# A change to a kernel

A Trainium2 kernel in raw Bass. Each change is traced through the code before it is run; then its result is given, and at the end why.

## The inputs

From the reference program:

~~~python
D_MODEL = 1024
BATCH = 1
SEQ = 512
DEPTH = 2
CHUNK = 64
N_META = 16
N_A_LAYERS = DEPTH // 2
N_B_LAYERS = DEPTH - N_A_LAYERS
D_RNN = 3 * D_MODEL // 2
N_LRU_BLOCKS = 16
LRU_BLOCK = D_RNN // N_LRU_BLOCKS
LRU_C = 8.0
CONV_A_WIDTH = 4
N_FOX_HEADS = 16
FOX_HEAD_DIM = D_MODEL // N_FOX_HEADS
Q_BLOCK = 128
D_FF = ((8 * D_MODEL // 3 + 255) // 256) * 256
CONV_F_WIDTH = 3
DN_ALPHA = (2 * DEPTH) ** 0.25
DN_BETA = (8 * DEPTH) ** -0.25
LN_EPS = 1e-5
SSD_D_INNER = D_MODEL
SSD_HEADDIM = 64
SSD_HEADS = SSD_D_INNER // SSD_HEADDIM
SSD_GROUPS = 2
SSD_STATE = 128
SSD_CONV = 5
SSD_CHUNK = 128
MLSTM_D = D_MODEL
MLSTM_HEADS = 8
MLSTM_HEADDIM = MLSTM_D // MLSTM_HEADS
MLSTM_CHUNK = 128
GLA_HEADS = 4
GLA_DK = D_MODEL // 2
GLA_DV = D_MODEL
GLA_HEAD_DK = GLA_DK // GLA_HEADS
GLA_HEAD_DV = GLA_DV // GLA_HEADS
GLA_RANK = 16
GLA_TAU = 16.0
GLA_CHUNK = 64
FFN_DIM = 11 * D_MODEL // 4
FFN_CONV = 3
NORM_EPS = 1e-6
SSD_XBC = SSD_D_INNER + 2 * SSD_GROUPS * SSD_STATE
def setup_inputs(seed=0):
    out = dict(first_inputs(seed))
    for name, value in second_inputs(seed + 1).items():
        if name != "x":
            out[name + "_2"] = value
    return out
def setup_inputs(seed=0):
    import zlib
    import numpy as np
    out = dict(_drawn_inputs(seed))
    spreads = {}
    factors = {'a_b_r': 25.186, 'a_b_i': 8.0, 'ab_ig_bias_2': 8.0}
    for name, (base, spread) in spreads.items():
        noise = np.random.default_rng([zlib.crc32(name.encode()), seed]).standard_normal(out[name].shape)
        drawn = base * np.exp(spread * noise) if base else spread * noise
        out[name] = jnp.asarray(drawn.astype(out[name].dtype))
    for name, factor in factors.items():
        out[name] = (out[name] * factor).astype(out[name].dtype)
    return out
~~~

## The kernel

This version passes the check below. Parts that the changes do not touch are left out, as marked.

~~~python
from contextlib import ExitStack
import concourse.bass as bass
from concourse import mybir
import numpy as np
F32 = mybir.dt.float32
ALU = mybir.AluOpType
ACT = mybir.ActivationFunctionType
AXX = mybir.AxisListType.X
ds = bass.ds
P = 128
D = 1024
KD = D // P
# ... lines 13 to 15 left out
T2 = SEQ
# ... lines 17 to 20 left out
NF = DFF // P
# ... lines 22 to 28 left out
for _name, _count in [("lru", 32), ("lru_out", 16), ("ffn0", 68), ("fox_f", 1), ("fox", 32), ("fox_out", 8), ("ffn1", 68),
# ... lines 30 to 36 left out
for _name, _count in [("a_conv", 12 * 5), ("a_br", 12), ("a_bi", 12), ("a_lam", 12), ("fox_fb", 1),
                      ("ln1_g", 16), ("ln1_b", 16), ("ln2_g", 16), ("ln2_b", 16), ("norm_g", 64),
                      ("ffn0", 8 * NF), ("ffn1", 8 * NF), ("ffn2", 8 * NF), ("ffn3", 8 * NF),
# ... lines 40 to 50 left out
for _name, _up, _ks in [("lru_out", 0, (8, 4)), ("ffn0", 11, (8, 8, 6)), ("fox_out", 0, (8,)), ("ffn1", 11, (8, 8, 6)),
# ... lines 52 to 74 left out
def build(nc, x_t, units, cols, gate_w2, out):
    ctx = ExitStack()
    with ctx:
# ... lines 78 to 82 left out
        Z = sb("stream", [P, KD, T1])
        A = sb("acts", [P, NF, T1])
# ... lines 85 to 88 left out
        MEANW = sb("mean_weights", [P, 3, P])
# ... lines 90 to 92 left out
        NORM_MU = sb("norm_mu", [P, T1])
        NORM_R = sb("norm_r", [P, T1])
        SMALL = sb("small", [P, 192])
        SCR = sb("scratch", [P, 20200])
        PS = ctx.enter_context(nc.psum_tensor("psum", [P, 8, 512], F32))
        PSF = PS[:, :, :].rearrange("p b c -> p (b c)")
        SQ_AT = 0
        def scratch(at, *shape):
            n = int(np.prod(shape))
            v = SCR[:, at:at + n]
            if len(shape) == 2:
                v = v.rearrange("p (a b) -> p a b", a=shape[0])
            if len(shape) == 3:
                v = v.rearrange("p (a b c) -> p a b c", a=shape[0], b=shape[1])
            return v
        def ps_tile(bank, T, rows=P):
            return PS[0:rows, bank:bank + 2, 0:HALF] if T == T1 else PS[0:rows, bank, 0:T]
        def sv(ap, T):
            return ap.rearrange("p (h t) -> p h t", h=2) if T == T1 else ap
        def parts(T):
            return [(0, 0, HALF), (1, HALF, HALF)] if T == T1 else [(0, 0, T)]
        def col(name, k=0, rows=P):
            if isinstance(k, int):
                return PAR[0:rows, COLS[name] + k:COLS[name] + k + 1]
            return PAR[0:rows, ds(k + COLS[name], 1)]
        w_full = [sem(f"w_full{b}") for b in range(SLOTS)]
        w_started = sem("w_started")
        tile_full = sem("tile_full")
        tile_free = sem("tile_free")
        loaded = sem("loaded")
        x_loaded = [sem(f"x_loaded{q}") for q in range(4)]
        w2_loaded = sem("w2_loaded")
        consts_ready = sem("consts_ready")
        out_done = sem("out_done")
        s_dve = sem("dve_chain")
        s_act = sem("act_chain")
        s_pool = sem("pool_chain")
        setup_lam = sem("setup_lam")
        setup_lam_act = sem("setup_lam_act")
        lam_ready = sem("lam_ready")
        sems = {}
        def S(name):
            if name not in sems:
                sems[name] = sem(name)
            return sems[name]
# ... lines 138 to 144 stand in the diff
        def when(name, what, n):
            order = FFNS if what in ("pad", "tap", "conv", "gelu", "act") else SUMMED if what == "sqsum" else NORMS
            return shared(what, name), n + PER[what] * order.index(name) + (what in ("conv", "act"))
        def credit(eng, *names):
            for name in names:
                eng.sem_inc(S(name), 1)
        def at_k(name, what):
            return shared(what, name), lambda k: when(name, what, k + 1)[1]
        q_tb, q_sb, q_st = scratch(5296, 8, 4, HALF), scratch(13744, 8, 4, P), scratch(17840, 8, HALF)
        q_product = S("quad_product")
        q_weight = S("quad_weight")
        q_moving = S("quad_moving")
        q_copied = S("quad_copied")
        q_added = S("quad_added")
        def combo(chunk, n, h):
            return q_tb[:, 4 * (chunk % 2) + n - 1, 0:h, :]
        def weight(q, n):
            return q_sb[:, 4 * q + n - 1, :, :]
        def kept(q, n, H):
            return q_st[:, 4 * q + n - 1, 0:H]
        def quad_bank(q, p, H):
            return PS[:, 3 * q + BANK_OF[p], 0:H]
        def product_done(i, b, p, q, before=0):
            return i * 14 + (14 * (b + 1 - before) + POS[p, q] + 1)
        def weight_ready(i, b, n, q):
            return i * 8 + (8 * b + 4 * q + n)
        def copy_done(i, b, n, q, before=0):
            return i * 8 + (8 * (b + 1 - before) + 2 * (n - 1) + q + 1)
        def add_done(i, b, what, q, before=0):
# ... lines 174 to 178 left out
        def z_ready(name, k):
            last = CHUNK_LAST[CHUNKS[out_of(name)] + {"lru": 1, "fox": 0, "mix": 1, "gla": 0}.get(name, 3)]
            return add_done(0, last - 1 + k // 4, "12", (k // 2) % 2)
# ... lines 182 to 200 left out
        for name, count in [("lru", 48), ("lru_out", 0), ("ffn0", 0), ("fox_f", 1), ("fox", 32), ("fox_out", 0), ("ffn1", 0),
# ... lines 202 to 220 left out
        def fox_pe(pe, unit, buffer_free, gemm, gemm_tokens, h):
            pe.wait_ge(tile_free, BUFS + TILES["fox_f"])
            s = unit(UNITS["fox_f"], 0, 0, 0)
            gemm(2 * (TILES["fox_f"] % 4), [(s, 0, KD)], h, T1, 0, 16, ready=lambda k: when("ffn0", "x", k + 1)).then_inc(tile_full, 1)
# ... lines 225 to 297 left out
        def fox_act(act, c, full):
            full("fox_f", 0, 0, 0)
            nc.scalar.activation(sv(fx_x[0:16, :], T1), ps_tile(2 * (TILES["fox_f"] % 4), T1, 16), ACT.Identity,
                                 bias=col("fox_fb", 0, 16)).then_inc(tile_free, 1)
            act.wait_ge(S("fx_abs"), 1)
            c(nc.scalar.activation(fx_e[0:16, :], fx_ab[0:16, :], ACT.Exp, scale=-1.0))
            nc.scalar.activation(fx_ab[0:16, :], fx_e[0:16, :], ACT.Ln, bias=SMALL[0:16, 182:183]).then_inc(S("fx_ln"), 1)
            bank = lambda j: FX_BANK[j]
            act.wait_ge(S("fx_zero"), 1)
            with act.Fori(0, KD) as i:
                act.wait_ge(S("fx_out"), i * 5 + 1)
                full("fox", i, 4, 0)
                for hh in range(2):
                    half = slice(64 * hh, 64 * hh + 64)
                    q = nc.scalar.activation(sv(fx_q[half, hh, :], T1), PS[half, bank(0):bank(0) + 2, 0:HALF], ACT.Copy, scale=0.125)
                q.then_inc(tile_free, 1)
                full("fox", i, 4, 1)
                for hh in range(2):
                    half = slice(64 * hh, 64 * hh + 64)
                    k = nc.scalar.activation(sv(fx_k[half, hh, :], T1), PS[half, bank(1):bank(1) + 2, 0:HALF], ACT.Copy)
                k.then_inc(tile_free, 1)
                full("fox", i, 4, 2)
                nc.scalar.activation(fx_v[0:META, 0, :], PS[0:META, bank(2) + 1, 0:P], ACT.Copy)
                nc.scalar.activation(fx_v[:, 1:5, :], PS[:, bank(2), :].rearrange("p (a b) -> p a b", a=4), ACT.Copy).then_inc(tile_free, 1)
                def scaled(n):
# ... lines 323 to 327 left out
                    nc.scalar.activation(fx_o[0:qn, 64 * hh:64 * hh + 64], PS[0:qn, 2, 64 * hh:64 * hh + 64], ACT.Copy,
                                         scale=fx_rs[0:qn, n % 4:n % 4 + 1]).then_inc(S("fx_on"), 1)
                for n, (ch, hh) in enumerate(STEPS):
# ... lines 331 to 336 left out
                    nc.scalar.activation(fx_p[0:qn, n % 2, 0:ke], PSF[0:qn, base:base + ke], ACT.Exp, bias=fx_nm[0:qn, n % 2:n % 2 + 1],
                                         accum_out=fx_sum[0:qn, n % 2:n % 2 + 1]).then_inc(S("fx_exp"), 1)
                    if n == 0:
                        full("fox", i, 4, 3)
                        nc.scalar.activation(sv(fx_sg, T1), ps_tile(bank(3), T1), ACT.Sigmoid).then_inc(tile_free, 1)
# ... lines 342 to 345 left out
        def fox_dve(dve, c):
            v = nc.vector
            c(v.memset(NORM_MU[:, :], 1.0))
# ... lines 349 to 361 left out
            c(v.tensor_tensor_scan(fx_c[0:16, :], NORM_MU[0:16, :], x, 0.0, ALU.mult, ALU.add))
            c(v.tensor_scalar(fx_nc[0:16, :], fx_c[0:16, :], -1.0, None, ALU.mult))
            with dve.Fori(0, KD) as i:
# ... lines 365 to 369 left out
                def output(ch):
                    qs, qn = CH[ch]
                    dve.wait_ge(S("fx_ot"), i * 5 + (ch + 1))
                    v.tensor_tensor(A[:, i, qs:qs + qn], PS[:, 3, 0:qn], fx_sg[:, qs:qs + qn], ALU.mult).then_inc(S("fx_out"), 1)
# ... lines 374 to 410 left out
        sd_sel = SMALL[:, 120:136]
        SD_PICK = A[:, :, :].rearrange("p n t -> p (n t)")[0:48, 16 * T1:16 * T1 + 2048].rearrange("p (h c) -> p h c", h=16)
        row_g, row_m = (A[0:48, q, 0:T2] for q in (20, 21))
# ... lines 414 to 434 left out
        def ssd_pe(pe, unit, buffer_free, gemm, gemm_tokens, h):
# ... lines 436 to 438 left out
            for j in range(NC4):
                for k in range(KD):
                    if j == 0:
                        pe.wait_ge(*when("mixin", "x", k + 1))
# ... lines 443 to 451 left out
            def turn_x(k):
# ... lines 453 to 457 left out
                for j in range(NC4):
                    mm = nc.tensor.transpose(PS[:, 7 - k % 2, P * j:P * j + P], A[:, k, P * j:P * j + P], ID[:, :])
# ... lines 460 to 587 left out
            for g in range(2):
                for k in range(4):
# ... lines 590 to 592 left out
                    mm = nc.tensor.matmul(PS[:, 6 + g, :], MEANW[:, 1, :], sd_sq[4 * g + k], start=(k == 0), stop=(k == 3))
                mm.then_inc(S("sd_ms"), 1)
            pe.wait_ge(S("sd_std"), 2)
        def ssd_act(act, c, full):
# ... lines 597 to 599 left out
            a.activation(mx_raw, PS[:, TILES["ssd_pre"] % 2, 0:256], ACT.Copy).then_inc(tile_free, 1)
            act.wait_ge(S("mx_abs"), 1)
            a.activation(mx_e, mx_ab, ACT.Exp, scale=-1.0).then_inc(S("mx_exp"), 1)
            def turned_x(k):
                act.wait_ge(S("sd_xtp"), k + 1)
                a.activation(sd_xt[:, :, P * k:P * k + P], quarters(PS[:, 7 - k % 2, :]), ACT.Copy).then_inc(S("sd_xtc"), 1)
            def silu(q):
# ... lines 607 to 610 left out
                else:
                    a.activation(A[:, q - 4, 0:T2], sd_y[:, q % 2, :], ACT.Silu).then_inc(S("sd_xs"), 1)
            def silu_z(k):
                full("ssd", 0, 0, 8 + k)
                a.activation(A[:, 8 + k, 0:T2], PS[:, (TILES["ssd"] + 8 + k) % 2, :], ACT.Silu).then_inc(tile_free, 1)
            act.wait_ge(S("mx_pad"), 1)
            for q in range(12):
# ... lines 618 to 624 left out
                if q == 3:
                    act.wait_ge(S("mx_sums"), 1)
                    a.activation(mx_cs, quarters(PS[:, 2, 0:256]), ACT.Copy).then_inc(S("mx_csc"), 1)
                    a.activation(ecs_cols, quarters(PS[:, 2, 0:256]), ACT.Exp).then_inc(S("mx_exps"), 1)
                    a.activation(mx_decay, PS[:, 3, :].rearrange("p (q j c) -> p q j c", q=2, j=NC4), ACT.Exp).then_inc(S("mx_exps"), 1)
                if q == 5:
                    act.wait_ge(S("mx_csp"), 1)
                    a.activation(SD_ROWS[0:48, :], PS[0:48, 4, :], ACT.Copy).then_inc(S("sd_rows"), 1)
                if q == 6:
                    for g in range(2):
                        act.wait_ge(S("sd_btp"), g + 1)
                        a.activation(sd_bt[:, g, :, :], quarters(PS[:, 5 + g, :]), ACT.Copy).then_inc(S("sd_btc"), 1)
                if q == 8:
                    act.wait_ge(S("mx_gp"), 1)
                    a.activation(row_g[0:40, :], PS[0:40, 4, :], ACT.Copy).then_inc(S("mx_gr"), 1)
# ... lines 640 to 651 left out
            def square(k):
                act.wait_ge(S("sd_out"), k + 1)
                a.activation(sd_sq[k], A[:, k, 0:T2], ACT.Square).then_inc(S("sd_sq"), 1)
            for hd in range(16):
# ... lines 656 to 658 left out
                for d in range(2):
                    for j in range(NC4):
                        at = T2 * d + P * j
                        fall = a.activation(sd_e[:, hd % 2, at:at + P], PS[:, 2 + 2 * (hd % 2) + d, P * j:P * j + P], ACT.Relu,
                                            bias=mx_cs[:, j, 32 * d + hd:32 * d + hd + 1], scale=-1.0)
# ... lines 664 to 670 left out
            for g in range(2):
                act.wait_ge(S("sd_ms"), g + 1)
                a.activation(sd_rms[:, g, :], PS[:, 6 + g, :], ACT.Sqrt, bias=SMALL[:, 181:182]).then_inc(S("sd_std"), 1)
        def conv_first(act, c, b, bank, w0, signal, freed):
            nc.scalar.activation(sd_xp[:, b, 2:2 + T2], PS[:, bank, :], ACT.Copy).then_inc(tile_free, 1)
            act.wait_ge(tile_free, freed)
            w = lambda k: PAR[:, w0 + k:w0 + k + 1]
            nc.scalar.activation(sd_y[:, b, :], sd_xp[:, b, 0:T2], ACT.Identity, bias=w(5), scale=w(0)).then_inc(S(signal), 1)
# ... lines 679 to 686 left out
        def ssd_dve(dve, c, log1p_of_exp):
# ... lines 688 to 779 left out
                ins.then_inc(S("sd_xdt"), 1)
            def masked(hd):
                dve.wait_ge(S("sd_exp"), hd + 1)
                e = sd_e[:, hd % 2, :]
                v.tensor_tensor(e, e, sd_cbm[:, hd // 8, :, :].rearrange("p d l -> p (d l)"), ALU.mult).then_inc(S("sd_ec"), 1)
            def output(p):
                dve.wait_ge(S("sd_y"), 2 * p + 2)
                y = A[:, p, 0:T2]
                c(v.scalar_tensor_tensor(out=y, in0=y, scalar=col("d_skip", p), in1=PS[:, 6 + p % 2, :], op0=ALU.mult, op1=ALU.add))
                dve.wait_ge(tile_free, BUFS + TILES["ssd"] + 8 + p + 1)
                v.tensor_tensor(y, y, A[:, 8 + p, 0:T2], ALU.mult).then_inc(S("sd_out"), 1)
            with_dt(0)
            for p in range(8):
                masked(2 * p)
                if p + 1 < 8:
                    with_dt(p + 1)
                masked(2 * p + 1)
                if p >= 1:
                    output(p - 1)
            output(7)
        def ssd_norm(dve, c):
            v = nc.vector
            for g in range(2):
                dve.wait_ge(S("sd_std"), g + 1)
                c(v.reciprocal(sd_rms[:, g, :], sd_rms[:, g, :]))
                for k in range(4 * g, 4 * g + 4):
                    v.scalar_tensor_tensor(out=A[:, k, 0:T2], in0=A[:, k, 0:T2], scalar=col("ssd_norm", k), in1=sd_rms[:, g, :],
                                           op0=ALU.mult, op1=ALU.mult).then_inc(S("sd_norm"), 1)
        def ssd_pool(pool, c):
            g_ = nc.gpsimd
            c(g_.tensor_tensor(sd_sel[0:48, :], ID[0:48, 0:16], ID[0:48, 32:48], ALU.add))
            g_.tensor_tensor(AFTER, UPPER[:, :], ID[:, :], ALU.subtract)
            g_.tensor_tensor(PRIOR, LOWER[:, :], ID[:, :], ALU.subtract)
            g_.tensor_copy(SD_PICK, sd_sel[0:48, :].rearrange("p (h o) -> p h o", o=1).to_broadcast([48, 16, P])).then_inc(S("sd_consts"), 1)
        ml_q, ml_k = scratch(0, T2), scratch(512, T2)
        ml_v, ml_o = scratch(1024, NC4, 130), scratch(1544, NC4, P)
        ml_m, ml_d, ml_h = scratch(2056, T2), scratch(2568, 2, NC4, T2), scratch(6664, NC4, P)
        ml_nd, ml_ad, ml_ss, ml_sq = scratch(7176, 2), scratch(7178, 2), scratch(7180, 4), scratch(7184, P)
        def mlstm_tile(pe, unit, buffer_free, gemm, gemm_tokens, h, i, j):
            buffer_free("mlstm", i, 4, j, 2)
            s = unit(UNITS["mlstm"], i, 4, j)
            bank = (TILES["mlstm"] + j) % 2
            if j % 4 < 2:
                gemm(bank, [(s, 0, KD)], h, T2).then_inc(tile_full, 1)
            else:
                gemm_tokens(bank, s, h, [(0, P * q, P * q, P) for q in range(NC4)]).then_inc(tile_full, 1)
        def mlstm_pe(pe, unit, buffer_free, gemm, gemm_tokens, h):
            tile = lambda i, j: mlstm_tile(pe, unit, buffer_free, gemm, gemm_tokens, h, i, j)
            def head(i, more):
                pe.wait_ge(S("ml_rm"), i + 1)
                pe.wait_ge(S("ml_out"), i + 1)
                apart(pe)
                for d in range(2):
                    mm = nc.tensor.matmul(PS[:, 2 + d, :], ONES[32 * d:32 * d + 8, :], ml_m[32 * d:32 * d + 8, :], start=True, stop=True)
                mm.then_inc(S("ml_bcast"), 1)
                tile(i, 2)
                pe.wait_ge(tile_free, i * 4 + (BUFS + TILES["mlstm"] + 2))
                def scores(j):
                    if j >= 2:
                        pe.wait_ge(S("ml_w"), i * 8 + 2 * (j - 1))
# ... lines 840 to 869 left out
        def mlstm_act(act, c, full):
            a = nc.scalar
            act.wait_ge(S("ml_ones"), 1)
            with act.Fori(0, 8) as i:
                bank = lambda j: (TILES["mlstm"] + j) % 2
                full("mlstm", i, 4, 0)
                a.activation(ml_q, PS[:, bank(0), :], ACT.Copy).then_inc(tile_free, 1)
                full("mlstm", i, 4, 1)
                a.activation(ml_k, PS[:, bank(1), :], ACT.Copy, scale=float(P) ** -0.5).then_inc(tile_free, 1)
# ... lines 879 to 884 left out
                a.activation(ml_v[:, :, 0:P], PS[:, bank(2), :].rearrange("p (j c) -> p j c", j=4), ACT.Copy).then_inc(tile_free, 1)
# ... lines 886 to 891 left out
                a.activation(ml_ss, ml_ss, ACT.Sqrt, bias=SMALL[:, 181:182], scale=1.0 / P).then_inc(S("ml_std"), 1)
                act.wait_ge(S("ml_ot"), i + 1)
                a.activation(A[:, i + 8, 0:T2], PS[:, 2, :], ACT.Copy, scale=col("mlstm_norm", i)).then_inc(S("ml_out"), 1)
# ... lines 895 to 964 left out
        def gla_pe(pe, unit, buffer_free, gemm, gemm_tokens, h):
            pe.wait_ge(tile_free, BUFS + TILES["gla_pre"])
            s = unit(UNITS["gla_pre"], 0, 0, 0)
            gemm(TILES["gla_pre"] % 2, [(s, 0, KD)], h, T2, 0, 48, ready=lambda k: when("glain", "x", k + 1)).then_inc(tile_full, 1)
# ... lines 969 to 1037 left out
        def gla_act(act, c, full):
# ... lines 1039 to 1041 left out
            a_.activation(gl_lr[0:48, :], PS[0:48, TILES["gla_pre"] % 2, :], ACT.Copy).then_inc(tile_free, 1)
            bank = lambda j: (TILES["gla"] + j) % 2
            def query_key(n):
                full("gla", 0, 0, 6 * n)
                a_.activation(gl_q, PS[:, bank(0), :], ACT.Copy, scale=float(P) ** -0.5).then_inc(tile_free, 1)
                full("gla", 0, 0, 6 * n + 1)
                a_.activation(gl_k, PS[:, bank(1), :], ACT.Copy).then_inc(tile_free, 1)
            def finish(n):
                for a in range(2):
                    act.wait_ge(S("gl_yt"), 2 * n + a + 1)
                    a_.activation(A[:, 2 * n + a, 0:T2], PS[:, 2 + a, :], ACT.Copy, scale=col("gla_norm", 2 * n + a)).then_inc(S("gl_out"), 1)
            query_key(0)
            for n in range(GLA_HEADS):
                act.wait_ge(S("gl_lg"), n + 1)
                for d in range(2):
                    a_.activation(gl_x[:, d, :], PS[:, 2 + d, :], ACT.Identity, bias=col("gate_b", n + 4 * d)).then_inc(S("gl_lx"), 1)
# ... lines 1058 to 1060 left out
                for d in range(2):
                    act.wait_ge(S("gl_ex"), 2 * n + d + 1)
                    a_.activation(gl_ab[:, d, :], gl_ab[:, d, :], ACT.Ln, bias=SMALL[:, 182:183]).then_inc(S("gl_ln"), 1)
                for a in range(2):
                    full("gla", 0, 0, 6 * n + 2 + a)
                    a_.activation(gl_v[:, :, P * a:P * a + P], quarters(PS[:, bank(2 + a), :]), ACT.Copy).then_inc(tile_free, 1)
# ... lines 1067 to 1075 left out
                for d in range(2):
                    act.wait_ge(S("gl_kp"), 2 * n + d + 1)
                    a_.activation(gl_kt[:, d, :, :], quarters(PS[:, 4 + d, :]), ACT.Copy).then_inc(S("gl_kt"), 1)
# ... lines 1079 to 1084 left out
                a_.activation(gl_ss, gl_ss, ACT.Sqrt, bias=SMALL[:, 181:182], scale=1.0 / 256).then_inc(S("gl_std"), 1)
# ... lines 1086 to 1141 left out
        def _(sp):
# ... lines 1143 to 1152 left out
            sp.wait_ge(*when("ffn3", "x", KD))
# ... lines 1154 to 1156 left out
        def _(pe):
# ... lines 1158 to 1167 left out
            def gemm(bank, slots, rhs, T, m0=0, m1=P, last=True, ready=None):
                for slot, first, count in slots:
                    s = slot if isinstance(slot, int) else slot()
                    for b, t, n in parts(T):
                        for q in range(count):
# ... lines 1173 to 1177 left out
                            if last and q == 0 and (b, t, n) == parts(T)[-1]:
# ... lines 1179 to 1190 left out
            def h2(k):
                return Z[:, k, 0:T2]
            def bank4(n):
                return 2 * (n % 4)
            def quads(i, b, u0, h, T, chunk, src, ready=None):
                H = T // 2
                for p, q in PRODUCTS:
# ... lines 1198 to 1202 left out
                    if p == 2:
                        pe.wait_ge(q_weight, weight_ready(i, b, 4, q))
                        pe.wait_ge(q_added, add_done(i, b, "11", q, before=1))
                        slot = unit(u0, i, 4, 2 * q)
                        weights, moving = lambda k: W[:, slot, h + k, :], lambda k: src(h + k, 0, H)
                    if p == 3:
                        pe.wait_ge(q_added, add_done(i, b, "22", q))
# ... lines 1210 to 1215 left out
                    if p == 5:
                        pe.wait_ge(q_weight, weight_ready(i, b, 1, q))
                        pe.wait_ge(q_moving, moving_ready(chunk, 1))
                        pe.wait_ge(q_added, add_done(i, b, "12", q, before=1))
                        weights, moving = lambda k: weight(q, 1)[:, k, :], lambda k: combo(chunk, 1, h)[:, k, 0:H]
                    if p == 6:
                        pe.wait_ge(q_weight, weight_ready(i, b, 2, q))
                        pe.wait_ge(q_moving, moving_ready(chunk, 2))
                        pe.wait_ge(q_copied, copy_done(i, b, 1, q))
                        weights, moving = lambda k: weight(q, 2)[:, k, :], lambda k: combo(chunk, 2, h)[:, k, 0:H]
                    if p == 7:
                        pe.wait_ge(q_weight, weight_ready(i, b, 3, q))
                        pe.wait_ge(q_moving, moving_ready(chunk, 3))
                        pe.wait_ge(q_copied, copy_done(i, b, 2, q))
                        weights, moving = lambda k: weight(q, 3)[:, k, :], lambda k: combo(chunk, 3, h)[:, k, 0:H]
                    for k in range(h):
                        if ready and q == 0 and p in (1, 2):
                            pe.wait_ge(*ready(k + (h if p == 2 else 0)))
                        mm = nc.tensor.matmul(out, weights(k), moving(k), start=(p in (1, 2, 5) and k == 0), stop=(k == h - 1),
                                              skip_group_check=(p != 2))
                    mm.then_inc(q_product, 1)
            def down(name, u0, b, chunk, T):
                for c, count in enumerate(KS[name]):
                    with pe.Fori(0, 2) as i:
                        quads(i, b + 2 * c, u0 + KD * c, count // 2, T, chunk + c, lambda k, t, e, c=c: A[:, KD * c + k, t:e])
            def projection(name, T):
                pe.wait_ge(tile_free, BUFS + TILES[name])
                down(name, UNITS[name], BODIES[name], CHUNKS[name], T)
# ... lines 1244 to 1257 stand in the diff
                    for b, t, n in parts(T):
                        mm = nc.tensor.matmul(PS[:, 2 + b, 0:n], MEANW[:, 0, :], A[:, k, t:t + n], start=(k == 0), stop=(k == KD - 1))
                mm.then_inc(shared("var", name), 1)
            def ffn(n, T, h, before):
                name = f"ffn{n}"
                normed = lambda k: when(before, "x", k + 1)
                pe.wait_ge(tile_free, BUFS + TILES[name])
                with pe.Fori(0, NF // 2) as i:
                    quads(i, BODIES[name], UNITS[name], KD // 2, T, CHUNKS[name], lambda k, t, e: h(k)[:, t:e], ready=normed)
                down(name, UNITS[name] + 2 * NF, BODIES[name] + NF // 2, CHUNKS[name] + 1, T)
            credit(pe, "ml_bcast")
            pe.sem_inc(q_product, 14)
            pe.wait_ge(consts_ready, 1)
            rc = scratch(1600, 3, T1)
            with pe.Fori(0, 4) as i:
                def lru_tile(j, slot, fn):
                    buffer_free("lru", i, 12, j, 4)
                    fn(bank4(j)).then_inc(tile_full, 1)
                def dense_tile(j, u):
                    s = unit(0, i, 8, u)
                    here = (lambda k: (x_loaded[k // 2], 16)) if j == 0 else None
                    lru_tile(j, s, lambda bank: gemm(bank, [(s, 0, KD)], x1, T1, ready=here))
                for j in range(3):
                    dense_tile(j, j)
                dense_tile(3, 3)
                pe.wait_ge(S("lru_conv"), i * 3 + 3)
                for g in range(2):
                    s = unit(0, i, 8, 4 + g)
                    for o in range(3):
                        pieces = [(q, k) for q, (oo, k) in enumerate(LRU_PIECES) if oo == o]
                        def blocks(bank):
                            for b, t, n in parts(T1):
# ... lines 1290 to 1307 left out
            norm("ffn1", T1, True)
# ... lines 1309 to 1324 left out
        def _(act):
# ... lines 1326 to 1330 left out
                act.wait_ge(tile_full, i * per + (TILES[name] + j + 1))
            def copies(i, b, T):
                H = T // 2
                for n, p, what in ((1, 1, "11"), (2, 6, "12"), (3, 7, "22")):
                    for q in range(2):
                        act.wait_ge(q_product, product_done(i, b, p, q))
                        act.wait_ge(q_added, add_done(i, b, what, q, before=1))
                        nc.scalar.activation(kept(q, n, H), quad_bank(q, p, H), ACT.Copy).then_inc(q_copied, 1)
            def down(name, b, T):
                H = T // 2
                for c in range(len(KS[name])):
                    with act.Fori(0, 2) as i:
                        copies(i, b + 2 * c, T)
                        for q in range(2):
                            act.wait_ge(q_product, product_done(i, b + 2 * c, 4, q))
                            act.wait_ge(q_added, add_done(i, b + 2 * c, "12", q, before=1))
                            nc.scalar.activation(kept(q, 4, H), quad_bank(q, 4, H), ACT.Copy).then_inc(q_copied, 1)
            def project(name, T):
                down(name, BODIES[name], T)
                squares(name, T)
            def squares(name, T):
                if T == T2:
                    norm_of = {"mix_out": "mix", "gla_out": "gla"}.get(name, name)
                    for k in range(KD):
                        act.wait_ge(q_added, z_ready(norm_of, k))
                        nc.scalar.activation(scratch(SQ_AT, KD, T2)[:, k, :], Z[:, k, 0:T2], ACT.Square).then_inc(shared("sq", norm_of), 1)
            def norm(name, T, src, centred, ready, ready_n, eps):
                if centred:
                    act.wait_ge(*when(name, "mean", 1))
                    nc.scalar.activation(sv(NORM_MU[:, 0:T], T), ps_tile(0, T), ACT.Copy).then_inc(shared("mu", name), 1)
                spare = 96 + NORMS.index(name)
                nc.scalar.activation(SMALL[:, spare:spare + 1], SMALL[:, eps:eps + 1], ACT.Sqrt)
                for k in range(KD if ready else 0):
                    act.wait_ge(ready, ready_n(k))
                    nc.scalar.activation(A[:, k, 0:T], src(k), ACT.Square).then_inc(shared("sq", name), 1)
                act.wait_ge(*when(name, "var", 1))
                nc.scalar.activation(sv(NORM_R[:, 0:T], T), ps_tile(2, T), ACT.Sqrt, bias=SMALL[:, eps:eps + 1]).then_inc(shared("std", name), 1)
                if centred:
                    for k in range(KD):
                        act.wait_ge(*when(name, "sc", k + 1))
                        nc.scalar.activation(X[:, k, :], Z[:, k, :], ACT.Identity, bias=bias_col(name, k)).then_inc(shared("x", name), 1)
            def bias_col(name, k):
                return {"lru": col("ln1_b", k), "ffn0": col("ln2_b", k), "fox": col("ln1_b", 8 + k), "ffn1": col("ln2_b", 8 + k)}[name]
            def ffn(n, T):
                name = f"ffn{n}"
                off, H, b = 2 if T == T1 else 1, T // 2, BODIES[f"ffn{n}"]
                xp, y, g = scratch(0, 4, 532), scratch(2128, 4, T1), scratch(4240, 2, T1)
                par = COLS[name]
                nc.scalar.activation(SMALL[:, 110 + n:111 + n], SMALL[:, 182:183], ACT.Gelu_apprx_tanh)
                act.wait_ge(*when(name, "pad", 1))
                with act.Fori(0, NF // 2) as i:
                    copies(i, b, T)
                    def tap(j):
                        w0 = 16 * i + (par + 8 * (j // 2) + 4 * (j % 2))
                        nc.scalar.activation(y[:, j, 0:T], xp[:, j, 0:T], ACT.Identity, bias=PAR[:, ds(w0 + 3, 1)],
                                             scale=PAR[:, ds(w0, 1)]).then_inc(shared("tap", name), 1)
                    act.wait_ge(*when(name, "act", i * 2))
                    for q in range(2):
                        act.wait_ge(q_product, product_done(i, b, 4, q))
                        act.wait_ge(*when(name, "conv", i * 4))
                        nc.scalar.activation(xp[:, 2 * q, off:off + H], quad_bank(q, 4, H), ACT.Copy).then_inc(q_copied, 1)
                        act.wait_ge(q_copied, copy_done(i, b, 4, q))
                        act.wait_ge(q_added, add_done(i, b, "22", q))
                        tap(2 * q)
                    for q in range(2):
                        act.wait_ge(*when(name, "conv", i * 4 + (q + 1)))
                        nc.scalar.activation(g[:, q, 0:T], y[:, 2 * q, 0:T], ACT.Gelu_apprx_tanh).then_inc(shared("gelu", name), 1)
                        act.wait_ge(q_added, add_done(i, b, "12", q))
# ... lines 1399 to 1402 left out
            nc.scalar.activation(SMALL[:, 12:24], SMALL[:, 0:12], ACT.Exp, scale=-1.0).then_inc(setup_lam_act, 1)
# ... lines 1404 to 1407 left out
            with act.Fori(0, 4) as i:
                c.loop(i, 3)
                act.wait_ge(S("lru_act"), i * 3 + 1)
                for j in range(3):
                    full("lru", i, 12, j)
                    nc.scalar.activation(sv(xp[:, j, 3:3 + T1], T1), ps_tile(2 * j, T1), ACT.Copy).then_inc(tile_free, 1)
                    act.wait_ge(tile_free, i * 12 + (BUFS + j + 1))
                    w0 = 15 * i + (COLS["a_conv"] + 5 * j)
                    nc.scalar.activation(rc[:, j, :], xp[:, j, 0:T1], ACT.Identity, bias=PAR[:, ds(w0 + 4, 1)],
                                         scale=PAR[:, ds(w0, 1)]).then_inc(S("lru_tap"), 1)
                def gate(j, t):
                    full("lru", i, 12, t)
                    nc.scalar.activation(sv(gg[:, j, :], T1), ps_tile(2 * (t % 4), T1), ACT.Gelu_apprx_tanh).then_inc(tile_free, 1)
                gate(0, 3)
                for g, dst, b in ((0, r, "a_br"), (1, ig, "a_bi")):
                    for j in range(3):
                        full("lru", i, 12, 4 + 3 * g + j)
                        nc.scalar.activation(sv(dst[:, j, :], T1), ps_tile(2 * ((4 + 3 * g + j) % 4), T1), ACT.Sigmoid,
                                             bias=col(b, i * 3 + j)).then_inc(tile_free, 1)
                act.wait_ge(tile_free, i * 12 + (BUFS + 10))
                for j in range(3):
                    c(nc.scalar.activation(aa[:, j, :], r[:, j, :], ACT.Exp, scale=SMALL[:, ds(i * 3 + (72 + j), 1)]))
                    nc.scalar.activation(th[:, j, :], r[:, j, :], ACT.Tanh, scale=SMALL[:, ds(i * 3 + (60 + j), 1)]).then_inc(S("lru_at"), 1)
                for j in range(3):
                    act.wait_ge(S("lru_m"), i * 3 + (j + 1))
                    nc.scalar.activation(mm[:, j, :], mm[:, j, :], ACT.Sqrt).then_inc(S("lru_sqrt"), 1)
# ... lines 1434 to 1437 left out
            z_src = lambda k: Z[:, k, :]
            norm("lru", T1, z_src, True, *at_k("lru", "ctr"), 180)
            ffn(0, T1)
            norm("ffn0", T1, z_src, True, *at_k("ffn0", "ctr"), 180)
            fox_act(act, c, full)
            project("fox_out", T1)
            norm("fox", T1, z_src, True, *at_k("fox", "ctr"), 180)
            ffn(1, T1)
            norm("ffn1", T1, z_src, True, *at_k("ffn1", "ctr"), 180)
            x2 = lambda k: X[:, k, META:T1]
            norm("mixin", T2, x2, False, *at_k("ffn1", "x"), 181)
# ... lines 1449 to 1463 left out
        def _(dve):
            c = Chain(dve, s_dve)
            v = nc.vector
            dve.sem_inc(q_added, 6)
# ... lines 1468 to 1494 left out
            def acts_of(c):
                return lambda k0, k1, a, z: A[:, KD * c + k0:KD * c + k1, a:z]
            def down(name, T):
                H, chunk = T // 2, CHUNKS[name] + (name in FFNS)
                b = BODIES[name] + (NF // 2 if name in FFNS else 0)
                for part in range(len(KS[name])):
# ... lines 1501 to 1504 left out
                    with dve.Fori(0, 2) as i:
                        if chained:
                            c.loop(i, chained)
                        if part > 0:
                            dve.wait_ge(q_added, add_done(i, b + 2 * (part - 1), "12", 1))
                        for what, p, n in (("22", 5, 3), ("11", 2, 1), ("21", 4, 4), ("12", 3, 2)):
                            for q in range(2):
                                m, t = 2 * q + (what[0] == "2"), H * (what[1] == "2")
                                z, x, add = Z[:, i * 4 + m, t:t + H], X[:, i * 4 + m, t:t + H], kept(q, n, H)
# ... lines 1514 to 1528 left out
                                v.tensor_tensor(z, add, z if chained else psum, ALU.add).then_inc(q_added, 1)
# ... lines 1530 to 1537 left out
            def ln(name, g, k0):
                dve.wait_ge(*when(name, "mu", 1))
                for k in range(KD):
                    dve.wait_ge(q_added, z_ready(name, k))
                    v.tensor_tensor(Z[:, k, :], Z[:, k, :], NORM_MU[:, :], ALU.subtract).then_inc(shared("ctr", name), 1)
                dve.wait_ge(*when(name, "std", 1))
                c(v.reciprocal(NORM_R[:, :], NORM_R[:, :]))
                for k in range(KD):
                    dve.wait_ge(*when(name, "ctr", k + 1))
                    v.scalar_tensor_tensor(out=Z[:, k, :], in0=Z[:, k, :], scalar=col(g, k0 + k), in1=NORM_R[:, :],
                                           op0=ALU.mult, op1=ALU.mult).then_inc(shared("sc", name), 1)
            def rms_in(name, g, into=None):
                dve.wait_ge(*when(name, "std", 1))
                c(v.reciprocal(NORM_R[:, 0:T2], NORM_R[:, 0:T2]))
                for k in range(KD):
                    v.scalar_tensor_tensor(out=Z[:, k, 0:T2], in0=X[:, k, META:T1], scalar=col("norm_g", g * 8 + k),
                                           in1=NORM_R[:, 0:T2], op0=ALU.mult, op1=ALU.mult).then_inc(shared("x", name), 1)
                    if into is not None and k == KD // 2 - 1:
                        dve.wait_ge(*when(name, "x", KD // 2))
                        moving(CHUNKS[into], 1, KD // 2, lambda k0, k1, a, z: Z[:, k0:k1, a:z], T2 // 2, T2)
                if into is not None:
                    dve.wait_ge(*when(name, "x", KD))
                    for m in range(2, 5):
                        moving(CHUNKS[into], m, KD // 2, lambda k0, k1, a, z: Z[:, k0:k1, a:z], T2 // 2, T2)
            def rms_out(name, g):
                dve.wait_ge(*when(name, "std", 1))
                c(v.reciprocal(NORM_R[:, 0:T2], NORM_R[:, 0:T2]))
                for k in range(KD):
                    c(v.scalar_tensor_tensor(out=Z[:, k, 0:T2], in0=Z[:, k, 0:T2], scalar=col("norm_g", g * 8 + k),
                                             in1=NORM_R[:, 0:T2], op0=ALU.mult, op1=ALU.mult))
                    v.tensor_tensor(X[:, k, META:T1], X[:, k, META:T1], Z[:, k, 0:T2], ALU.add).then_inc(shared("x", name), 1)
                dve.wait_ge(*when(name, "x", KD))
            def ffn(n, T, before):
# ... lines 1571 to 1575 left out
                v.memset(xp[:, :, T + off:T + 2] if T == T2 else xp[:, :, 0:2], 0.0).then_inc(shared("pad", name), 1)
                if T == T1:
                    for m in range(1, 5):
                        dve.wait_ge(*when(before, "x", KD // 2 if m == 1 else KD))
                        moving(chunk, m, KD // 2, lambda k0, k1, a, z: X[:, k0:k1, a:z], H, T)
                def body(i):
                    for what, p, keep in (("22", 5, 3), ("11", 2, 1)):
                        for q in range(2):
# ... lines 1584 to 1586 left out
                            v.tensor_tensor(xp[:, at[0], at[1]:at[1] + H], kept(q, keep, H), quad_bank(q, p, H), ALU.add).then_inc(q_added, 1)
                    def conv(j, order):
                        dve.wait_ge(*when(name, "tap", i * 4 + order))
# ... lines 1590 to 1592 left out
                        v.scalar_tensor_tensor(out=y[:, j, 0:T], in0=xp[:, j, 2:2 + T], scalar=PAR[:, ds(w0 + 2, 1)],
                                               in1=y[:, j, 0:T], op0=ALU.mult, op1=ALU.add).then_inc(shared("conv", name), 1)
                    conv(0, 1)
                    conv(2, 2)
                    for q in range(2):
                        dve.wait_ge(q_product, product_done(i, b, 3, q))
                        v.tensor_tensor(xp[:, 2 * q + 1, off + H:off + T], kept(q, 2, H), quad_bank(q, 3, H), ALU.add).then_inc(q_added, 1)
                    conv(1, 3)
                    conv(3, 4)
                    for q in range(2):
                        dve.wait_ge(*when(name, "gelu", i * 2 + (q + 1)))
                        dve.wait_ge(*when(name, "conv", i * 4 + (q + 3)))
                        v.tensor_tensor(A[:, i * 2 + q, 0:T], g[:, q, 0:T], y[:, 2 * q + 1, 0:T], ALU.mult).then_inc(shared("act", name), 1)
# ... lines 1606 to 1609 left out
                dve.wait_ge(*when(name, "act", KD))
# ... lines 1611 to 1613 left out
                dve.wait_ge(*when(name, "act", NF))
                down(name, T)
            dve.wait_ge(loaded, 16)
            lam, e, z, t, poly = [SMALL[:, 12 * q:12 * q + 12] for q in range(5)]
            v.scalar_tensor_tensor(out=lam, in0=PAR[:, COLS["a_lam"]:COLS["a_lam"] + 12], scalar=-1.0,
                                   in1=PAR[:, COLS["a_lam"]:COLS["a_lam"] + 12], op0=ALU.mult, op1=ALU.max).then_inc(setup_lam, 1)
            c(v.memset(SMALL[:, 180:181], 1e-5))
            c(v.memset(SMALL[:, 181:182], 1e-6))
            c(v.memset(SMALL[:, 182:183], 1.0))
# ... lines 1623 to 1626 left out
            c(v.tensor_scalar(SMALL[:, 60:72], poly, 8.0, None, ALU.mult))
            v.tensor_scalar(SMALL[:, 72:84], poly, -8.0, None, ALU.mult).then_inc(lam_ready, 1)
# ... lines 1629 to 1631 left out
            with dve.Fori(0, 4) as i:
# ... lines 1633 to 1651 left out
                for j in range(3):
                    dve.wait_ge(tile_free, i * 12 + (BUFS + 10 + j))
                    v.tensor_tensor(A[:, i * 3 + j, :], gg[:, j, :], r[:, j, :], ALU.mult).then_inc(S("lru_act"), 1)
# ... lines 1655 to 1660 left out
            dve.wait_ge(*when("ffn0", "x", KD))
# ... lines 1662 to 1664 left out
            ln("ffn1", "ln2_g", 8)
            dve.wait_ge(*when("ffn1", "x", KD))
# ... lines 1667 to 1682 left out
        def _(pool):
# ... lines 1684 to 1686 left out
            for q, n in enumerate((D, 512, 256)):
                c(g.memset(MEANW[:, q, :], 1.0 / n))
# ... lines 1689 to 1693 left out
            g.memset(NORM_MU[:, :], 0.0).then_inc(consts_ready, 1)
            def weights(i, b, u0, h):
                for q in range(2):
                    slots = []
                    for j in (2 * q, 2 * q + 1):
                        u = u0 + j
                        slots.append(u % SLOTS)
                        pool.wait_ge(w_full[u % SLOTS], i * 16 + 16 * (u // SLOTS + 1))
                    row = lambda r, half: W[:, slots[r], half * h:half * h + h, :]
                    s = lambda n: weight(q, n)[:, 0:h, :]
                    pool.wait_ge(q_product, product_done(i, b, 5, q, before=1))
                    g.tensor_tensor(s(1), row(1, 0), row(1, 1), ALU.add).then_inc(q_weight, 1)
                    pool.wait_ge(q_product, product_done(i, b, 6, q, before=1))
                    pool.wait_ge(q_weight, weight_ready(i, b, 1, q))
                    g.tensor_tensor(s(2), s(1), row(0, 0), ALU.subtract).then_inc(q_weight, 1)
                    pool.wait_ge(q_product, product_done(i, b, 7, q, before=1))
                    g.tensor_tensor(s(3), row(0, 0), row(1, 0), ALU.subtract).then_inc(q_weight, 1)
                    pool.wait_ge(q_product, product_done(i, b, 3, q, before=1))
                    pool.wait_ge(q_weight, weight_ready(i, b, 2, q))
                    g.tensor_tensor(s(4), row(0, 1), s(2), ALU.subtract).then_inc(q_weight, 1)
            def down(name):
                b, u0 = BODIES[name], UNITS[name]
                if name in FFNS:
                    with pool.Fori(0, NF // 2) as i:
                        weights(i, b, u0, KD // 2)
                    b, u0 = b + NF // 2, u0 + 2 * NF
                for part, count in enumerate(KS[name]):
                    with pool.Fori(0, 2) as i:
                        weights(i, b + 2 * part, u0 + KD * part, count // 2)
# ... lines 1723 to 1729 stand in the diff
                    T = src(0).shape[-1]
                    g.tensor_tensor(NORM_MU[:, 0:T], src(0) if k == 1 else NORM_MU[:, 0:T], src(k), ALU.add).then_inc(shared(what + "sum", name), 1)
            z = lambda k: Z[:, k, :]
            sq = lambda k: scratch(SQ_AT, KD, T2)[:, k, :]
            down("lru_out")
            sums("lru", "z", z)
            down("ffn0")
            sums("ffn0", "z", z)
            down("fox_out")
            sums("fox", "z", z)
            down("ffn1")
            sums("ffn1", "z", z)
            ssd_pool(pool, c)
            mlstm_pool(pool, c)
            down("mix_out")
            sums("mix", "sq", sq)
            down("ffn2")
            sums("ffn2", "sq", sq)
            pool.wait_ge(S("gl_out"), 8 + 1)
            down("gla_out")
            sums("gla", "sq", sq)
            down("ffn3")
            sums("ffn3", "sq", sq)
def _unit_cols(w, c0, n=P):
    k = w.shape[0] // P
    return w[:, c0:c0 + n].reshape(k, P, n).transpose(1, 0, 2)
def _layout(inputs):
# ... lines 1757 to 1804 left out
    put_ffn("ffn1", f["f_w_in"][1], f["f_w_out"][1])
# ... lines 1806 to 1889 left out
~~~

## The check

Each version is built for the chip and then run in the instruction-level simulator with its race detector on. The run must end, and the outputs must be finite and agree with the reference within bounds. A version can fail by a data race, a semaphore race, a deadlock, NaN or inf, wrong values, a read of memory that it has not written, or a refusal by the build. The simulator fills memory that was never written with NaN and refuses most reads of bytes that still belong to an earlier tile.

## Change 1, to the kernel above

~~~diff
--- before.py
+++ after.py
@@ -138,7 +138,8 @@
         NORMS = ["lru", "ffn0", "fox", "ffn1", "mixin", "mix", "ffn2in", "ffn2", "glain", "gla", "ffn3in", "ffn3"]
         SUMMED = ["mix", "ffn2", "gla", "ffn3"]
         FFNS = ["ffn0", "ffn1", "ffn2", "ffn3"]
-        PER = {"mean": 1, "mu": 1, "ctr": KD, "sc": KD, "sq": KD, "zsum": KD - 1, "sqsum": KD - 1, "var": 1, "std": 1, "x": KD,
+        SUMS = KD // 2
+        PER = {"mean": 1, "mu": 1, "ctr": KD, "sc": KD, "sq": KD, "zsum": SUMS - 1, "sqsum": SUMS - 1, "var": 1, "std": 1, "x": KD,
                "pad": 1, "tap": 2 * NF, "conv": 2 * NF, "gelu": NF, "act": NF}
         def shared(what, name):
             return S(("ffn_" if what in ("pad", "tap", "conv", "gelu", "act") else "norm_") + what)
@@ -1244,14 +1245,22 @@
             def norm(name, T, centred, summed=False):
                 if centred:
                     pe.wait_ge(tile_free, BUFS + {"lru": TILES["ffn0"], "ffn0": TILES["fox_f"], "fox": TILES["ffn1"], "ffn1": TILES["ssd_pre"]}[name])
-                    pe.wait_ge(*when(name, "zsum", KD - 1))
+                    pe.wait_ge(*when(name, "zsum", SUMS - 1))
                     for b, t, n in parts(T):
-                        mm = nc.tensor.matmul(PS[:, b, 0:n], MEANW[:, 0, :], NORM_MU[:, t:t + n], start=True, stop=True)
+                        nc.tensor.matmul(PS[:, b, 0:n], MEANW[:, 0, :], NORM_MU[:, t:t + n], start=True, stop=False)
+                    for k in range(SUMS, KD):
+                        pe.wait_ge(q_added, z_ready(name, k))
+                        for b, t, n in parts(T):
+                            mm = nc.tensor.matmul(PS[:, b, 0:n], MEANW[:, 0, :], Z[:, k, t:t + n], start=False, stop=(k == KD - 1))
                     mm.then_inc(shared("mean", name), 1)
                 if summed:
                     pe.wait_ge(tile_free, BUFS + {"mix": TILES["ffn2"], "ffn2": TILES["gla_pre"], "gla": TILES["ffn3"], "ffn3": TILES["end"]}[name])
-                    pe.wait_ge(*when(name, "sqsum", KD - 1))
-                    nc.tensor.matmul(PS[:, 2, 0:T], MEANW[:, 0, :], NORM_MU[:, 0:T], start=True, stop=True).then_inc(shared("var", name), 1)
+                    pe.wait_ge(*when(name, "sqsum", SUMS - 1))
+                    nc.tensor.matmul(PS[:, 2, 0:T], MEANW[:, 0, :], NORM_MU[:, 0:T], start=True, stop=False)
+                    for k in range(SUMS, KD):
+                        pe.wait_ge(*when(name, "sq", k + 1))
+                        mm = nc.tensor.matmul(PS[:, 2, 0:T], MEANW[:, 0, :], scratch(SQ_AT, KD, T2)[:, k, :], start=False, stop=(k == KD - 1))
+                    mm.then_inc(shared("var", name), 1)
                     return
                 for k in range(KD):
                     pe.wait_ge(*when(name, "sq", k + 1))
@@ -1723,7 +1732,7 @@
             def sums(name, what, src):
                 ready = (lambda k: (q_added, z_ready(name, k))) if what == "z" else (lambda k: when(name, what, k + 1))
                 pool.wait_ge(*ready(0))
-                for k in range(1, KD):
+                for k in range(1, SUMS):
                     pool.wait_ge(*ready(k))
                     if k > 1:
                         pool.wait_ge(*when(name, what + "sum", k - 1))
~~~

### Trace

1. The diff in order.
   - Hunk 1 adds `SUMS = KD // 2` = 4. `PER["zsum"]` and `PER["sqsum"]` fall from 7 to 3.
   - Hunk 2, centred: PE waits for `zsum` 3 instead of 7. It writes PSUM banks 0 and 1 from `NORM_MU` with `start=True`, then adds `Z[:, 4..7, :]` after `q_added` waits. `mean` is incremented by the last matmul.
   - Hunk 2, summed: PE waits for `sqsum` 3, writes bank 2 with `start=True`, then adds the squares 4..7 from scratch after `sq` waits. `var` is incremented by the last matmul.
   - Hunk 3: the Pool loop is `range(1, SUMS)`, so k = 1, 2, 3.

2. Semaphore counts. Pool increments `zsum` at k = 1, 2, 3, three per norm. `when("lru","zsum",3)` is 3 + 3·0 = 3. If `order` is `NORMS`, `ffn1` has index 3, so its wait is 3 + 9 = 12. Four centred norms give 12 increments in all. For `sqsum` the order is `SUMMED`: `mix` waits for 3 and `ffn3` for 3 + 9 = 12. Pool's inner wait `when(name, what + "sum", k - 1)` runs for k = 2 and 3 with n = 1 and 2, both already produced by Pool itself. The counts agree, and no deadlock comes from here.

3. Values. Pool's k = 1 forms src(0)+src(1), and k = 2, 3 add the next two. PE adds rows 4 to 7. The weights are all `MEANW[:, 0, :]`, set to 1/D, so the total is the same mean. For T1, each k writes both halves `b`, and each bank gets one `start=True` and four `start=False`. The two groups lie in different banks, so neither `first_mm` clears the other's bits. The arithmetic closes.

4. New reads of `Z[:, k, :]`, k = 4..7. `z_ready(name, k)` is `add_done(0, last - 1 + k // 4, "12", (k // 2) % 2)`. For k = 4 this is body `last`, q = 0; for k = 7 it is q = 1. The DVE loop is ordered "22", "11", "21", "12", each over q. Row m = 2q + (what[0] == "2") therefore has both halves written by the time its "12" increment comes. The next writer of Z is `ln`, behind `when(name, "mu", 1)`. ACT increments that after waiting for `mean`, which the last of these matmuls posts. The Z reads are ordered.

5. New reads of `scratch(SQ_AT, KD, T2)[:, k, :]`. ACT writes them in `squares` with an increment of `sq` each, and PE waits for `when(name, "sq", k + 1)`. `rms_out` follows through `std`, which needs `var`. For the printed path the squares stay in place until `var`. Operands are fp32 SBUF into PSUM with 512 columns at most, which fits one bank.

6. The weakened wait and the PSUM banks. Which accesses did `zsum` 7 order before the write to banks 0 and 1? The seventh sum needed `z_ready(name, 7)`, the "12" add of q = 1 in body `last`. DVE issues that after every other add of that body, so all its PSUM reads were over. `zsum` 3 needs only `z_ready(name, 3)`, the "12" add of q = 1 in body `last - 1`. Body `last` writes Z rows 4..7 and is not covered.

7. Do the products of body `last` live in these banks? `quad_bank(q, p, H)` is `PS[:, 3 * q + BANK_OF[p], 0:H]`. `BANK_OF` is in a left-out line. The step of 3 per q suggests banks 0, 1, 2 for q = 0 and 3, 4, 5 for q = 1. Products with `start` are p = 1, 2 and 5, three accumulation chains per q. The reuse waits show the last reader of two of them: p = 2 waits for the "11" add of the previous body, and p = 5 waits for the "12" add. Any two of banks 0, 1, 2 then include at least one chain whose last reader is a DVE add.

8. Does another wait order PE's mean matmul after those adds?
   - `tile_free`: copies of quads increment `q_copied`, adds increment `q_added`, and neither touches `tile_free`. `lru_out`, `ffn0` and `fox_out` have tile count 0 in the printed list. It covers nothing here.
   - PE's own waits in body `last`: p = 3 waits for `add_done(i, b, "22", q)` of its own body. In DVE order "22" q=0 and "22" q=1 come before "11" q=0, "11" q=1, "21" and "12". The "12" add reads p = 3 (`("12", 3, 2)`), so it necessarily follows that product. No printed PE wait asks for this body's "11" or "12" add; the others carry `before=1`. Lines 1198 to 1202 and 1210 to 1215 are left out.
   - The new `pe.wait_ge(q_added, z_ready(name, k))` for k = 4 comes after the `start=True` matmuls and protects only what follows.

9. By hand for `lru`, q = 0. DVE finishes body `last - 1`, and Pool adds rows 0..3, reaching `zsum` 3. Meanwhile PE runs the 14 products of body `last`, each with its own waits. After its last product PE meets `zsum` 3, which may already hold, and issues the matmul into bank 0, then bank 1. DVE still has "11" and "12" reads with q = 0 to do, from `quad_bank(0, 2, H)` and `quad_bank(0, 3, H)`. PE writing and DVE reading one bank are unordered. The Trainium skill on PSUM says two different engines on one bank and quadrant at once raise a collision and that readers mostly get wrong data. Even without overlap in a cycle, a product may be overwritten before it is added.

10. The summed path. `sqsum` 3 needs squares 0..3, which ACT issues after all its copies in `down`. These wait for `z_ready` of k = 0..3, again body `last - 1`. Bank 2 holds a q = 0 chain if `BANK_OF` spans 0 to 2. When that chain is p = 2 or p = 5/3, the same unordered DVE read exists. This is a second place, dependent on the unseen map.

11. Weighing. Counts, sums and the new operand reads hold. The fault is that the first matmul of the mean now starts before the last body's PSUM products are known to be consumed, met first in the `lru` norm. A detector of unordered accesses should report it before any comparison of values. Wrong values would be the next possibility. The forecast is a PSUM data race.

Verdict before the run: it fails with a data race (chance of passing: 5 in 100).

### Result

The version failed with a data race.

~~~text
PsumBankConflict: PSUM bank conflict (core 0): PE WRITE(psum) and the earlier Activation READ(psum) both use PSUM bank 0, partitions 0-31, and nothing orders them: the earlier instruction is Activation instruction #128 and engine PE is only synchronized with Activation instructions through #127.
Prior Instruction I-7356 : ACT Activation wait:S[quad_added]>=R[Activation_tmp_7327] out=[dt.float32@scratch_set+18632:[[20200, 128], [1, 264]]] in=[dt.float32@psum_set:[[4096, 128], [1, 264]], 0, 1, 0] func=ActivationFunctionType.Copy  update:S[quad_copied]++1
Current Instruction I-1454 :  PE Matmult wait:S[norm_zsum]>=3 out=[dt.float32@psum_set:[[4096, 128], [1, 264]]] in=[dt.float32@norm_mu_set:[[528, 128], [1, 264]], dt.float32@mean_weights_set:[[384, 128], [1, 128]]] start_tensor_calc=True stop_tensor_calc=False tile_size=(128, 128) tile_position=(0, 0) 
~~~

## Trying a fix

Steps 6 and 9 found it: `norm_zsum` 3 leaves body `last` uncovered. The reported reader is ACT #128, likewise uncovered: scratch 18632 is `kept(0, 4, H)`. Step 10's bank 2 and `ssd_pool`'s `SD_PICK` write into rows of `A` share the slip, so Pool's last sum must wait for row 7.

~~~diff
--- before.py
+++ after.py
@@ -1734,5 +1734,5 @@
                 pool.wait_ge(*ready(0))
                 for k in range(1, SUMS):
-                    pool.wait_ge(*ready(k))
+                    pool.wait_ge(*ready(KD - 1 if k == SUMS - 1 else k))
                     if k > 1:
                         pool.wait_ge(*when(name, what + "sum", k - 1))
~~~

The third sum now waits for `ready(7)`, as the seventh did before the change, so `zsum` 3 and `sqsum` 3 again follow the last body's adds and, likely through the left-out waits of DVE, its copies. Pool also reaches `ssd_pool` only after the `ffn1` products have read `A`. No count changes, and the awaited adds depend on no sum. The remaining risk is PE's new reads of `Z` and the squares, which `mean` and `var` guard. Chance of passing: 90 in 100.

The patched version passed the check.

The run confirms that holding the third sum for row 7 removes the reported conflict; it does not show that bank 2 or `SD_PICK` was faulty by itself, and nothing was run on a chip. The patch cures the fault but gives up Pool's sum of row 3 ahead of the last body, which its data do not need. "Pool's last sum must wait" is too strong: by the printed code, separate waits before PE's first matmuls and in `ssd_pool` should serve, which no run tried. The left-out waits were guessed, and said to be likely.

## Why change 1 failed

Two engines on one PSUM bank and quadrant must be ordered, as the message and the Trainium skill's PSUM page require. In the passing kernel the seventh `zsum` gave that order: it needed the last "12" add, which DVE issues after the "21" add that uses `kept(q, 4, H)`. The wait that holds this add for the Activation copy is not in the printed lines, so that link is inferred from the data it needs and from the passing runs.

On a chip, not run, the skill page gives `PSUM_COLLISION` and wrong reads; the copy could also read the mean instead.

The trace in hindsight. Steps 6 and 8 decided it: the weakened wait leaves body `last` uncovered. Step 9 named a DVE read as the other side, but the reported one is an Activation read, a reader that the trace missed. Steps 7, 9 and 10 leaned on the left-out `BANK_OF`; the result settles only that p = 4, q = 0 is in bank 0. Step 10's bank 2 was not reported.

The trace also missed what Pool writes next. After the `ffn1` sums, `ssd_pool` fills `SD_PICK` from `16 * T1`, rows 16 to 19 of `A`, which the last body still reads as `A[:, KD * c + k, t:e]` with c = 2. The seventh sum had held Pool back there as well, and the third sum of the patched version does so again; no run tested that hazard alone.

To carry over. When a change shortens a summing loop whose count another engine waits on, list every access the old count ordered transitively, including other engines' PSUM reads and the buffers that the summing engine writes next.
